# Opening of the block kernel: finer first loads, weight units 1–3 in column halves, ScalarE table warm-up and reordered root

A Trainium2 kernel in raw Bass, reviewed for correctness before it was run.

## The reference

~~~python
import math
import jax, jax.numpy as jnp
from jax import lax
import numpy as np
D_MODEL = 1024
BATCH = 1
SEQ = 256
DEPTH = 1
CHUNK = 64
CONV_WIDTH = 1024
CONV_K = 3
SSM_WIDTH = 512
SSM_GROUP = 16
SSM_GROUPS = SSM_WIDTH // SSM_GROUP
SSM_STATE = 64
DT_MIN = 1e-3
DT_MAX = 1e-1
N_BRANCHES = 2
IN_COLS = 3 * CONV_WIDTH + SSM_WIDTH + N_BRANCHES * D_MODEL
N_EXPERT_GROUPS = 4
EXPERTS_PER_GROUP = 8
N_EXPERTS = N_EXPERT_GROUPS * EXPERTS_PER_GROUP
EXPERT_FF = 512
TOP_K_INNER = 2
EPS = 1e-6
kernel_name = "hybrid_conv_s5_hiermoe_block"
def rms_norm(x, g):
    xf = x.astype(jnp.float32)
    y = xf * lax.rsqrt(jnp.mean(xf * xf, axis=-1, keepdims=True) + EPS)
    return (y * g.astype(jnp.float32)).astype(x.dtype)
def short_conv_branch(xc, bg, cg, conv_w, conv_b, w_out):
    v = cg * xc
    y = lax.conv_general_dilated(
        v, conv_w.astype(v.dtype), window_strides=(1,), padding=[(CONV_K - 1, 0)],
        dimension_numbers=("NWC", "WIO", "NWC"), feature_group_count=CONV_WIDTH)
    y = y + conv_b
    return (bg * y) @ w_out
def _ssm_combine(e1, e2):
    a1, s1 = e1
    a2, s2 = e2
    return a1 * a2, a2 * s1 + s2
def s5_branch(u, a_re, a_im, log_dt, b_re, b_im, c_re, c_im, d_skip, w_glu_a, w_glu_b):
    bsz, length, _ = u.shape
    f32 = jnp.float32
    uf = u.astype(f32).reshape(bsz, length, SSM_GROUPS, SSM_GROUP)
    lam = lax.complex(a_re.astype(f32), a_im.astype(f32))
    dt = jnp.exp(log_dt.astype(f32))[:, None]
    a_bar = jnp.exp(lam * dt)
    b = lax.complex(b_re.astype(f32), b_im.astype(f32))
    b_bar = ((a_bar - 1.0) / lam)[..., None] * b
    bu = lax.complex(jnp.einsum("gnh,blgh->blgn", b_bar.real, uf),
                     jnp.einsum("gnh,blgh->blgn", b_bar.imag, uf))
    a_seq = jnp.broadcast_to(a_bar[None, None], bu.shape)
    _, states = lax.associative_scan(_ssm_combine, (a_seq, bu), axis=1)
    y = (jnp.einsum("ghn,blgn->blgh", c_re.astype(f32), states.real)
         - jnp.einsum("ghn,blgn->blgh", c_im.astype(f32), states.imag))
    y = y.reshape(bsz, length, SSM_WIDTH) + d_skip.astype(f32) * u.astype(f32)
    y = jax.nn.gelu(y).astype(u.dtype)
    return (y @ w_glu_a) * jax.nn.sigmoid(y @ w_glu_b)
def hier_moe(h, w_route_group, b_route_group, w_route_expert, b_route_expert,
             w_gate, w_up, w_down):
    bsz, length, d = h.shape
    t = bsz * length
    hf = h.reshape(t, d)
    f32 = jnp.float32
    pg = jax.nn.softmax((hf @ w_route_group + b_route_group).astype(f32), axis=-1)
    pg_top, g_idx = lax.top_k(pg, 1)
    le = (hf @ w_route_expert + b_route_expert).astype(f32).reshape(t, N_EXPERT_GROUPS, EXPERTS_PER_GROUP)
    le_sel = jnp.take_along_axis(le, g_idx[:, :, None], axis=1)[:, 0]
    pe = jax.nn.softmax(le_sel, axis=-1)
    pe_top, e_idx = lax.top_k(pe, TOP_K_INNER)
    pe_top = pe_top / jnp.sum(pe_top, axis=-1, keepdims=True)
    weights = pg_top * pe_top
    expert_ids = g_idx * EXPERTS_PER_GROUP + e_idx
    combine = jnp.sum(jax.nn.one_hot(expert_ids, N_EXPERTS, dtype=f32) * weights[..., None], axis=1)
    out = jnp.zeros((t, d), f32)
    for e in range(N_EXPERTS):
        a = jax.nn.silu(hf @ w_gate[e]) * (hf @ w_up[e])
        out = out + combine[:, e:e + 1] * (a @ w_down[e]).astype(f32)
    return out.astype(h.dtype).reshape(bsz, length, d)
def setup_inputs(seed: int = 0) -> dict:
    key = jax.random.key(seed)
    ks = jax.random.split(key, 24)
    f32 = jnp.float32
    nrm = lambda k, shape, scale: jax.random.normal(k, shape, f32) * scale
    L_, D = DEPTH, D_MODEL
    G, N, H = SSM_GROUPS, SSM_STATE, SSM_GROUP
    return {
        "x": nrm(ks[0], (BATCH, SEQ, D), 1.0),
        "norm_mix": 1.0 + nrm(ks[1], (L_, D), 0.01),
        "w_in": nrm(ks[2], (L_, D, IN_COLS), D ** -0.5),
        "conv_w": nrm(ks[3], (L_, CONV_K, 1, CONV_WIDTH), CONV_K ** -0.5),
        "conv_b": nrm(ks[4], (L_, CONV_WIDTH), 0.01),
        "w_conv_out": nrm(ks[5], (L_, CONV_WIDTH, D), CONV_WIDTH ** -0.5),
        "ssm_a_re": -0.5 + nrm(ks[6], (L_, G, N), 0.01),
        "ssm_a_im": jnp.pi * jnp.arange(N, dtype=f32)[None, None, :] + nrm(ks[7], (L_, G, N), 0.01),
        "ssm_log_dt": jax.random.uniform(ks[8], (L_, G), f32, math.log(DT_MIN), math.log(DT_MAX)),
        "ssm_b_re": nrm(ks[9], (L_, G, N, H), (2 * H) ** -0.5),
        "ssm_b_im": nrm(ks[10], (L_, G, N, H), (2 * H) ** -0.5),
        "ssm_c_re": nrm(ks[11], (L_, G, H, N), (2 * N) ** -0.5),
        "ssm_c_im": nrm(ks[12], (L_, G, H, N), (2 * N) ** -0.5),
        "ssm_d": nrm(ks[13], (L_, SSM_WIDTH), 1.0),
        "w_glu_a": nrm(ks[14], (L_, SSM_WIDTH, D), SSM_WIDTH ** -0.5),
        "w_glu_b": nrm(ks[15], (L_, SSM_WIDTH, D), SSM_WIDTH ** -0.5),
        "gate_bias": nrm(ks[16], (L_, N_BRANCHES, D), 0.01),
        "w_o": nrm(ks[17], (L_, D, D), D ** -0.5),
        "norm_ffn": 1.0 + nrm(ks[18], (L_, D), 0.01),
        "w_route_group": nrm(ks[19], (L_, D, N_EXPERT_GROUPS), D ** -0.5),
        "b_route_group": nrm(ks[20], (L_, N_EXPERT_GROUPS), 0.01),
        "w_route_expert": nrm(ks[21], (L_, D, N_EXPERTS), D ** -0.5),
        "b_route_expert": nrm(ks[22], (L_, N_EXPERTS), 0.01),
        "w_gate": nrm(jax.random.fold_in(ks[23], 0), (L_, N_EXPERTS, D, EXPERT_FF), D ** -0.5),
        "w_up": nrm(jax.random.fold_in(ks[23], 1), (L_, N_EXPERTS, D, EXPERT_FF), D ** -0.5),
        "w_down": nrm(jax.random.fold_in(ks[23], 2), (L_, N_EXPERTS, EXPERT_FF, D), EXPERT_FF ** -0.5),
        "norm_final": 1.0 + nrm(jax.random.fold_in(ks[23], 3), (D,), 0.01),
    }
def reference(x, norm_mix, w_in, conv_w, conv_b, w_conv_out, ssm_a_re, ssm_a_im, ssm_log_dt,
              ssm_b_re, ssm_b_im, ssm_c_re, ssm_c_im, ssm_d, w_glu_a, w_glu_b, gate_bias, w_o,
              norm_ffn, w_route_group, b_route_group, w_route_expert, b_route_expert,
              w_gate, w_up, w_down, norm_final):
    bsz, length, d = x.shape
    c0, c1, c2, c3 = CONV_WIDTH, 2 * CONV_WIDTH, 3 * CONV_WIDTH, 3 * CONV_WIDTH + SSM_WIDTH
    for l in range(DEPTH):
        h = rms_norm(x, norm_mix[l])
        p = h @ w_in[l]
        xc, bg, cg, u, gl = p[..., :c0], p[..., c0:c1], p[..., c1:c2], p[..., c2:c3], p[..., c3:]
        gates = jax.nn.sigmoid(gl.reshape(bsz, length, N_BRANCHES, d) + gate_bias[l])
        ya = short_conv_branch(xc, bg, cg, conv_w[l], conv_b[l], w_conv_out[l])
        yb = s5_branch(u, ssm_a_re[l], ssm_a_im[l], ssm_log_dt[l], ssm_b_re[l], ssm_b_im[l],
                       ssm_c_re[l], ssm_c_im[l], ssm_d[l], w_glu_a[l], w_glu_b[l])
        mixed = gates[..., 0, :] * ya + gates[..., 1, :] * yb
        x = x + mixed @ w_o[l]
        h2 = rms_norm(x, norm_ffn[l])
        x = x + hier_moe(h2, w_route_group[l], b_route_group[l], w_route_expert[l],
                         b_route_expert[l], w_gate[l], w_up[l], w_down[l])
    return rms_norm(x, norm_final)
_drawn_inputs = setup_inputs
def setup_inputs(seed=0):
    import zlib
    import numpy as np
    out = dict(_drawn_inputs(seed))
    spreads = {}
    factors = {'conv_b': 3.541,
     'ssm_a_re': 64.0,
     'ssm_log_dt': 16.452,
     'ssm_b_re': 25.32,
     'ssm_b_im': 17.075,
     'ssm_c_im': 12.059,
     'gate_bias': 8.0,
     'norm_ffn': 2.712,
     'b_route_group': 3.612,
     'b_route_expert': 8.0,
     'norm_final': 34.49,
     'ssm_a_im': 4.196,
     'ssm_c_re': 8.0}
    for name, (base, spread) in spreads.items():
        noise = np.random.default_rng([zlib.crc32(name.encode()), seed]).standard_normal(out[name].shape)
        drawn = base * np.exp(spread * noise) if base else spread * noise
        out[name] = __import__('jax').numpy.asarray(drawn.astype(out[name].dtype))
    for name, factor in factors.items():
        out[name] = (out[name] * factor).astype(out[name].dtype)
    return out
~~~

## The kernel before

This version passed the check below.

Parts that the change does not touch are left out, as marked.

~~~python
from contextlib import ExitStack
import concourse.bass as bass
from concourse import mybir
D = 1024
T = 256
P = 128
KD = D // P
TB = T // P
SSM = 512
YB = SSM // P
GROUPS, STATE, GH = 32, 64, 16
ST = GROUPS * STATE // P
NEG, EG, NE = 4, 8, 32
FF = 512
KF = FF // P
EPS = 1e-6
UNIT = 4096
RING = 8
MIX_RING = 7
NEIGHBOURS = (RING, RING + 1, 3, 4, 5, 6, RING + 3, 0, 1, 2, MIX_RING, RING + 2)
MIX_UNITS = 17
U_PIECES = 4
U_BANKS = (4, 5, 6, 7)
SLOTS = 32
PACK = P // SLOTS
PACKS = NE // PACK
PACK_UNITS = 12
ROUNDS = T // SLOTS
OVER_AT = 2
HEAD = 3
LAST_COLUMNS = ((2, 0, 512), (3, 512, 256), (1, 768, 256))
LAST_DOWN = ((0, 0, 2), (0, 2, KF), (1, 0, KF), (2, 0, KF - 1), (2, KF - 1, KF))
def expert_units_in_order():
    units = [(0, "pair", w) for w in range(8)] + [(0, "rows", c) for c in range(KF)]
    for pk in range(1, PACKS - 1):
        units += [(pk, what, e) for what in ("gate", "up", "down") for e in range(PACK)]
    last = PACKS - 1
    units += [(last, "pair", w) for w in range(8)]
    return units + [(last, "columns", i) for i in range(len(LAST_DOWN))]
UNITS = expert_units_in_order()
TRANSFERS = [(v, 1) for v in range(PACK_UNITS + 2)]
# ... lines 42 to 44 left out
UNSELECTED = 1.0e4
TWO_PI = 6.283185307179586
PI_HI, PI_MID = 6.28125, 0.0019350051879882812
PI_LO = TWO_PI - PI_HI - PI_MID
ROUNDER = 12582912.0
PI_CLAMP = 3.1415925
EULER = 2.718281828459045
MASKED = -1.0e30
R_GMIX, R_ARE, R_AIM, R_LOGDT, R_CONVW, R_CONVB, R_GATEB, R_SSMD, R_GFFN, N_COLS = \
    0, 8, 24, 40, 56, 80, 88, 104, 108, 116
N_LOGITS = NEG + NE
STATES_KEPT = 6
GATE_LAG = 2
# ... lines 58 to 80 left out
def block_kernel(nc, x_in, x_columns, columns, mix, s5_b, s5_c, norm_ffn, route_w, route_b, first, middle, last_slices, last_left, last_third, last_most, last_least,
# ... lines 82 to 85 left out
    ALU = mybir.AluOpType
    ACT = mybir.ActivationFunctionType
    AX = mybir.AxisListType
    SCHEDULE = mixer_schedule()
    ctx = ExitStack()
    with ctx:
        def sb(name, shape, dt=f32):
            return ctx.enter_context(nc.sbuf_tensor(name, shape, dt))
        def sem(name):
            return ctx.enter_context(nc.semaphore(name))
# ... lines 96 to 118 left out
        most = sb("most", [P, 1], i32)
        def region(name, n, flat=None):
            if flat is None:
                flat = sb(name, [P, n])
            def view(at, *shape):
                size = 1
                for d in shape:
# ... lines 126 to 185 left out
        BT = s5_region(0, YB, 2, P)
        CT = s5_region(1024, 2, YB, P)
# ... lines 188 to 194 left out
        bank = [ctx.enter_context(nc.psum_tensor(f"bank{i}", [P, 512], f32)) for i in range(8)]
# ... lines 196 to 206 left out
        left_half = sem("left_half")
        right_half = sem("right_half")
        gate_half = sem("gate_half")
        fin_in = sem("fin_in")
        fin_psum = sem("fin_psum")
        fin_ready = sem("fin_ready")
        consts = sem("consts")
        pool_step = sem("pool_step")
        act_step = sem("act_step")
        dve_step = sem("dve_step")
        sumsq = sem("sumsq")
        meansq = sem("meansq")
        rstd = sem("rstd")
        x_cols_in = [sem(f"x_cols_in{i}") for i in range(U_PIECES)]
        u_in = [sem(f"u_in{i}") for i in range(U_PIECES)]
        h_raw_ready = sem("h_raw_ready")
        square_step = sem("square_step")
        square_psum = sem("square_psum")
        mean_ready = sem("mean_ready")
        root_ready = sem("root_ready")
        hT_ready = sem("hT_ready")
        dt_ready = sem("dt_ready")
        u_psum = sem("u_psum")
        u_ready = sem("u_ready")
        expo_ready = sem("expo_ready")
        rho_ready = sem("rho_ready")
        angle_ready = sem("angle_ready")
        sines_ready = sem("sines_ready")
        k_ready = sem("k_ready")
        ct_ready = sem("ct_ready")
        rot_ready = sem("rot_ready")
# ... lines 238 to 304 left out
        SLOT_ORDER = [RING, RING + 1] + [u % MIX_RING for u in range(MIX_UNITS - MIX_RING, MIX_UNITS - 2)] + \
# ... lines 306 to 309 left out
        LEFT, RIGHT, TOKENS = (len(SLOT_ORDER) - i for i in (3, 2, 1))
        HALF = UNIT // 2
        FURTHER = {LEFT: 1, RIGHT: 2, TOKENS: 3, PACK_UNITS: 1, PACK_UNITS + 1: 1}
        def slot_of(v):
            return SLOT_ORDER[v] if v < len(SLOT_ORDER) else NEIGHBOURS[v % len(NEIGHBOURS)]
        def transfer_of(v):
            return next((first, n) for first, n in TRANSFERS if first <= v < first + n)
        def units_before(pk, what=None):
            return sum(p < pk or (p == pk and what is not None and w in what) for p, w, _ in UNITS)
        def mix_slot(u):
            return slot_memory(u % MIX_RING)
        def transfers_to(slot, units):
            return sum(u % MIX_RING == slot for u in units if u != U_U)
        def last_mix_unit(slot):
            return max(u for u in range(MIX_UNITS) if u % MIX_RING == slot)
        def mix_loaded(eng, u):
            eng.wait_ge(loaded[u % MIX_RING], 16 * transfers_to(u % MIX_RING, range(u + 1)))
        def w8(u):
            return mix_slot(u).rearrange("p (k n) -> p k n", k=KD)
        U_U, U_PARTS, U_CO, U_GLU, U_WO = 0, {"x": 1, "b": 2, "c": 3, "ga": 4, "gb": 5}, 11, (13, 14), (15, 16)
        def glu_half(u):
            return mix_slot(u).rearrange("p (i k n) -> p i k n", i=2, k=4)
        PIECES = ((0, 0, 512, 4), (0, 512, 512, 5), (1, 0, 512, 6), (1, 512, 384, 7), (1, 896, 128, 0))
        TURNED_BANKS, LOGIT_BANKS, RANK_BANKS = (0, 1, 2, 3, 2), (3, 1), (3, 1)
        KEPT = 3
        LAST = len(PIECES) - 1
        def chunks(i):
            _, c0, n, _ = PIECES[i]
            return range(c0 // P, (c0 + n) // P)
        def turned_tokens(i):
            ks = chunks(i)
            return (x2T[:, 0:len(ks), :],
                    bank[TURNED_BANKS[i]][:, 0:len(ks) * P].rearrange("p (k t) -> p k t", t=P))
        ACT_BANK, Y_BANK, CO_BANKS = 0, 3, (0, 2, 1)
        def conv_bank(j):
# ... lines 345 to 353 left out
            part = slice(c0, c0 + n)
            return (h2[:, b, :, c0 // KD:(c0 + n) // KD].rearrange("p k q -> p q k"),
                    x_sb[:, b, part].rearrange("p (q k) -> p q k", k=KD),
                    g_ffn[:, part].rearrange("p (q k) -> p q k", k=KD))
        GATHER_PARTS, GATHER_BANKS = ((0,), (1, 2, 3), (4, 5, 6, 7)), (0, 2, 3)
        def gathered(part):
            ks = GATHER_PARTS[part]
            return (xT[:, ks[0]:ks[-1] + 1, :],
                    bank[GATHER_BANKS[part]][:, 0:len(ks) * P].rearrange("p (k s) -> p k s", k=len(ks)))
        def state(t):
            t %= STATES_KEPT
            return s_first[:, t] if t < 4 else s_more[:, t - 4]
        block = ctx.enter_context(nc.Block())
        @block.sync
        def _(sp):
            sp.dma_start(cols[:], columns[:]).then_inc(cols_in, 16)
            def first_piece(c):
                sp.dma_start(w8(U_U)[:, 2 * c:2 * c + 2, :].rearrange("p k n -> p (k n)"),
                             mix[U_U, :, 1024 * c:1024 * c + 1024]).then_inc(u_in[c], 16)
            for c in range(U_PIECES):
                sp.dma_start(x_raw[:, 2 * c:2 * c + 2, :].rearrange("p k t -> p (k t)"), x_columns[c]).then_inc(x_cols_in[c], 16)
                if c == 0:
                    first_piece(0)
            for c in range(1, U_PIECES):
                first_piece(c)
            for u in range(1, MIX_UNITS):
                if u == 4:
                    sp.dma_start(BT.rearrange("p b i n -> p (b i n)"), s5_b[:]).then_inc(b_in, 16)
                    sp.dma_start(c_raw.rearrange("p i t h -> p (i t h)"), s5_c[:]).then_inc(c_in, 16)
                if u == 5:
                    sp.dma_start(wr.rearrange("p k n -> p (k n)"), route_w[:]).then_inc(route_in, 16)
                    sp.dma_start(br[:], route_b[:]).then_inc(route_in, 16)
                if u >= MIX_RING:
                    sp.wait_ge(units_used, u - MIX_RING + 1)
                sp.dma_start(mix_slot(u), mix[u]).then_inc(loaded[u % MIX_RING], 16)
            gate_v = w_gate[0].rearrange("e (p k) n -> p e (k n)", p=P)
            up_v = w_up[0].rearrange("e (p k) n -> p e (k n)", p=P)
            down_v = w_down[0].rearrange("e (p c) n -> p e (c n)", p=P)
            def expert_source(pk, what, part):
                if what == "pair":
                    return first[part] if pk == 0 else last_slices[part // 4, :, UNIT * (part % 4):UNIT * (part % 4) + UNIT]
# ... lines 395 to 400 left out
            def load_expert_units(v, n):
# ... lines 402 to 410 left out
                sp.dma_start(all_slots[:, place:place + n, :].rearrange("p i n -> p (i n)"),
                             rows[:, UNIT * (at % 4):UNIT * (at % 4 + n)]).then_inc(slots[taken[0]][1], 16)
            def load_expert_unit(v):
                dst, landed = slots[slot_of(v)]
                src = expert_source(*UNITS[v])
                if v >= len(SLOT_ORDER):
                    assert slot_of(v - len(SLOT_ORDER)) == slot_of(v)
                    sp.wait_ge(expert_units, v - len(SLOT_ORDER) + 1)
                elif slot_of(v) == RING + 3:
                    sp.wait_ge(glu_psum, 2 * KD)
                elif slot_of(v) == MIX_RING:
                    sp.wait_ge(mixed_ready, KD)
                elif slot_of(v) < RING:
                    sp.wait_ge(units_used, last_mix_unit(slot_of(v)) + 1)
                sp.dma_start(dst[:, 0:src.shape[1]], src).then_inc(landed, 16)
            def load_left():
                dst, landed = slots[slot_of(LEFT)]
                src = expert_source(*UNITS[LEFT])
                sp.wait_ge(left_half, 1)
                sp.dma_start(dst[:, 0:HALF], src[:, 0:HALF]).then_inc(landed, 16)
                sp.wait_ge(wo_psum, KEPT)
                sp.dma_start(dst[:, HALF:UNIT], src[:, HALF:UNIT]).then_inc(landed, 16)
            def load_right():
                dst, landed = slots[slot_of(RIGHT)]
# ... lines 435 to 437 left out
                sp.wait_ge(right_half, 1)
                sp.dma_start(dst[:, 0:at], src[:, 0:at]).then_inc(landed, 16)
                load_second_tokens()
                sp.wait_ge(wo_psum, LAST)
                sp.dma_start(dst[:, HALF:HALF + at], src[:, HALF:HALF + at]).then_inc(landed, 16)
                sp.wait_ge(wo_psum, LAST + 1)
                sp.dma_start(dst.rearrange("p (h n) -> p h n", h=2)[:, :, at:HALF],
                             src.rearrange("p (h n) -> p h n", h=2)[:, :, at:HALF]).then_inc(landed, 16)
            def load_tokens_part(c0, c1):
                dst, landed = slots[slot_of(TOKENS)]
                sp.dma_start(dst[:, c0:c1], expert_source(*UNITS[TOKENS])[:, c0:c1]).then_inc(landed, 16)
            def pieces_kept(n):
                sp.wait_ge(sumsq, n)
# ... lines 451 to 468 left out
            def load_halves(v):
# ... lines 470 to 472 left out
                sp.wait_ge(gate_half, first_unit + 1)
                sp.dma_start(dst[:, HALF:UNIT], src[:, HALF:UNIT]).then_inc(landed, 16)
                sp.wait_ge(expert_units, first_unit + 1)
                sp.dma_start(dst[:, at:HALF], src[:, at:HALF]).then_inc(landed, 16)
            def over_load():
                with sp.Fori(1, ROUNDS) as rnd:
                    with sp.If(most_r > rnd * SLOTS):
                        with sp.Fori(0, PACKS) as it:
                            base = ((rnd - 1) * PACKS + it + 1) * PACK_UNITS
                            sp.wait_ge(over_units, base)
                            for w in range(PACK_UNITS):
# ... lines 484 to 487 left out
                                sp.dma_start(slots[w % (2 * PACK)][0].rearrange("p (e n) -> p e n", e=1),
                                             view[:, bass.ds(it * PACK + e, 1), :]).then_inc(landed, 16)
            sp.wait_ge(s_ready, ST)
            sp.wait_ge(q_used, ST)
# ... lines 492 to 523 left out
        def _(pool):
# ... lines 525 to 533 left out
            nc.gpsimd.affine_select(out=ident[:], in_=ident[:], compare_op=ALU.not_equal, fill=1.0, base=0,
                                    pattern=[[-1, P]], channel_multiplier=1).then_inc(consts, 1)
            nc.gpsimd.memset(minus_one[:], -1.0)
            pool.wait_ge(cols_in, 16)
            nc.gpsimd.tensor_tensor(dt_t[:], eul[:], cols[:, R_LOGDT:R_LOGDT + ST], ALU.pow).then_inc(dt_ready, 1)
            nc.gpsimd.memset(ones16[:], 1.0)
            nc.gpsimd.memset(v_sb, 0.0)
            nc.gpsimd.memset(lowT[:, 1], 0.0)
            nc.gpsimd.memset(highT[:, 1], 0.0)
            nc.gpsimd.memset(lowT[:, 0], 1.0)
            nc.gpsimd.memset(highT[:, 0], 1.0).then_inc(consts, 1)
            pool.wait_ge(expo_ready, 1)
            nc.gpsimd.tensor_tensor(s5c[:, 2, :], eul[:], s5c[:, 1, :], ALU.pow).then_inc(rho_ready, 1)
# ... lines 547 to 588 left out
            def norm_factor(b):
                pool.wait_ge(meansq, 1 + b)
                nc.gpsimd.tensor_tensor(stat[:, 4 + b:5 + b], stat[:, 2 + b:3 + b], halfneg[:, 0:1], ALU.pow).then_inc(rstd, 1)
            pool.wait_ge(ffn_in, 16)
            times_gain(0)
            times_gain(1)
            norm_factor(0)
            times_gain(2)
            times_gain(3)
            times_gain(LAST)
            norm_factor(1)
            route_weights()
            for b in range(TB):
                pool.wait_ge(meansq, 1 + TB + b)
                nc.gpsimd.tensor_tensor(stat[:, 4 + b:5 + b], stat[:, 2 + b:3 + b], halfneg[:, 0:1], ALU.pow).then_inc(rstd, 1)
        @block.scalar
        def _(act):
            steps = [0]
            def link(ins):
                steps[0] += 1
                ins.then_inc(act_step, 1)
                act.wait_ge(act_step, steps[0])
            act.wait_ge(cols_in, 16)
            for k in range(KD):
                if k % 2 == 0:
                    act.wait_ge(x_cols_in[k // 2], 16)
                nc.scalar.activation(h_raw[:, k, :], x_raw[:, k, :], ACT.Copy,
                                     scale=cols[:, R_GMIX + k:R_GMIX + k + 1]).then_inc(h_raw_ready, 1)
            act.wait_ge(angle_ready, 1)
            nc.scalar.activation(s5c[:, 5, :], s5c[:, 4, :], ACT.Sin)
            nc.scalar.activation(s5c[:, 6, :], s5c[:, 4, :], ACT.Sin, scale=0.5).then_inc(sines_ready, 1)
            act.wait_ge(mean_ready, 1)
            nc.scalar.activation(rstd_row, mean_row, ACT.Sqrt).then_inc(root_ready, 1)
            def main(what, n):
                if what == "x":
                    act.wait_ge(xbc_psum, 3 * n + 1)
                    if n >= 2:
                        act.wait_ge(z_ready, n - 1)
                    nc.scalar.activation(xs[:, n % 2, :], bank[ACT_BANK][:, 0:T], ACT.Copy).then_inc(xs_ready, 1)
                elif what == "ga":
                    act.wait_ge(ga_psum, n + 1)
                    nc.scalar.activation(mixed[:, n, :], bank[gate_bank("ga", n)][:, 0:T], ACT.Sigmoid,
                                         bias=cols[:, R_GATEB + n:R_GATEB + n + 1]).then_inc(ga_ready, 1)
                elif what == "gb":
                    act.wait_ge(gb_psum, n + 1)
                    nc.scalar.activation(gate_b[:, n, :], bank[gate_bank("gb", n)][:, 0:T], ACT.Sigmoid,
                                         bias=cols[:, R_GATEB + KD + n:R_GATEB + KD + n + 1]).then_inc(gb_ready, 1)
            def gelu(b):
                act.wait_ge(ypre_ready, b + 1)
# ... lines 638 to 652 left out
            def square_piece(i):
# ... lines 654 to 657 left out
                nc.scalar.activation(x2_junk[:, 0:n], x_sb[:, b, c0:c0 + n], ACT.Square,
                                     accum_out=stat[:, 6 + i:7 + i]).then_inc(sumsq, 1)
            def keep_turned(i):
                act.wait_ge(x2T_psum, i + 1)
                nc.scalar.activation(*turned_tokens(i), ACT.Copy).then_inc(x2T_act, 1)
            def norm_block(b, pieces):
                act.wait_ge(rstd, 1 + b)
                act.wait_ge(xg_pool, pieces)
                nc.scalar.activation(h2[:, b], h2[:, b], ACT.Copy, scale=stat[:, 4 + b:5 + b]).then_inc(h2_ready, 1)
            def keep_x2(i):
                b, c0, n, to = PIECES[i]
                act.wait_ge(x2_ready, i + 1)
                nc.scalar.activation(bank[to][:, 0:n], x_sb[:, b, c0:c0 + n], ACT.Copy).then_inc(x2_kept, 1)
            for i in range(KEPT):
                square_piece(i)
# ... lines 673 to 685 left out
            def keep_weights(o, done, from_bank):
                act.wait_ge(wselT_psum[o], done)
                nc.scalar.activation(wselT, bank[from_bank][:, 0:TB * P].rearrange("p (b t) -> p b t", b=TB),
                                     ACT.Copy).then_inc(wselT_ready[o], 1)
            def expert_pack(o, done, gate_used, routing=False):
                for part in range(2):
# ... lines 692 to 695 left out
                    act.wait_ge(gather_psum[o], done * 3 - 2 + part)
                    nc.scalar.activation(*gathered(part), ACT.Copy).then_inc(xT_act[o], 1)
                if routing:
                    keep_weights(o, done, 2)
# ... lines 700 to 704 left out
                nc.scalar.activation(actT, bank[0][:].rearrange("p (c s) -> p c s", c=KF),
                                     ACT.Copy).then_inc(actT_ready[o], 1)
                act.wait_ge(down_psum[o], done * 2 - 1)
                nc.scalar.activation(y_sb[:, 0:512], bank[2][:], ACT.Copy).then_inc(y_act[o], 1)
            def over_experts():
                with act.Fori(1, ROUNDS) as rnd:
# ... lines 711 to 718 left out
            for pk in range(OVER_AT):
                expert_pack(0, pk + 1, gate_used(pk), routing=pk == 0)
                if pk == 1:
                    for h in range(2):
                        act.wait_ge(fin_psum, h + 1)
                        nc.scalar.activation(g_fin[:, 512 * h:512 * h + 512], bank[h][:], ACT.Copy).then_inc(fin_ready, 1)
            act.wait_ge(most_ready, 1)
            most_r = act.value_load(most[0:1, 0:1], min_val=0, max_val=T)
# ... lines 727 to 733 left out
            for part, (_, at, n) in enumerate(LAST_COLUMNS):
                for b in range(TB):
                    i = TB * part + b
                    act.wait_ge(moe_psum, i + 1)
                    nc.scalar.activation(junk[:, i, 0:n], bank[4 + 2 * b + at // 512][:, at % 512:at % 512 + n], ACT.Square,
                                         accum_out=stat[:, 6 + i:7 + i]).then_inc(sumsq, 1)
            for b in range(TB):
                act.wait_ge(rstd, 3 + b)
                act.wait_ge(fg_ready, b + 1)
                nc.scalar.activation(o_sb[:, b, 0:512], o_sb[:, b, 0:512], ACT.Copy, scale=stat[:, 4 + b:5 + b]).then_inc(out_act, 1)
        @block.vector
        def _(dve):
            steps = [0]
            def link(ins):
                steps[0] += 1
                ins.then_inc(dve_step, 1)
                dve.wait_ge(dve_step, steps[0])
            V = nc.vector
            for piece in range(U_PIECES):
                dve.wait_ge(x_cols_in[piece], 16)
                raw = x_raw[:, 2 * piece:2 * piece + 2, :].rearrange("p k t -> p (k t)")
                V.tensor_tensor(squares[:, piece], raw, raw, ALU.mult).then_inc(square_step, 1)
                if piece >= 1:
                    dve.wait_ge(square_step, 2 * piece)
                    V.tensor_tensor(square_sum, squares[:, 0] if piece == 1 else square_sum, squares[:, piece], ALU.add)\
                        .then_inc(square_step, 1)
            dve.wait_ge(square_step, 2 * U_PIECES - 1)
            V.tensor_tensor(square_sum[:, 0:T], square_sum[:, 0:T], square_sum[:, T:2 * T], ALU.add).then_inc(square_step, 1)
            dve.wait_ge(cols_in, 16)
            dve.wait_ge(dt_ready, 1)
            are, aim = cols[:, R_ARE:R_ARE + ST], cols[:, R_AIM:R_AIM + ST]
            def c(i):
                return s5c[:, i, :]
            V.tensor_tensor(c(1), are, dt_t[:], ALU.mult).then_inc(expo_ready, 1)
            link(V.tensor_tensor(c(3), aim, dt_t[:], ALU.mult))
# ... lines 769 to 773 left out
            dve.wait_ge(square_psum, 1)
            V.tensor_scalar(mean_row, bank[1][:, 0:T], 1.0 / D, EPS, ALU.mult, ALU.add).then_inc(mean_ready, 1)
            link(V.tensor_tensor(c(8), are, are, ALU.mult))
            link(V.tensor_tensor(c(9), aim, aim, ALU.mult))
            link(V.tensor_tensor(c(8), c(8), c(9), ALU.add))
            link(V.reciprocal(c(9), c(8)))
            def inverse_root():
                off = square_sum[:, T:2 * T]
                dve.wait_ge(root_ready, 1)
                link(V.reciprocal(rstd_row, rstd_row))
                link(V.tensor_tensor(off, rstd_row, rstd_row, ALU.mult))
# ... lines 785 to 787 left out
            def normed_tokens():
                dve.wait_ge(h_raw_ready, KD)
                for piece in range(U_PIECES):
                    V.tensor_tensor(hT[:, 2 * piece:2 * piece + 2, :], h_raw[:, 2 * piece:2 * piece + 2, :],
                                    rstd_row.unsqueeze(1).to_broadcast([P, 2, T]), ALU.mult).then_inc(hT_ready, 2)
            inverse_root()
            normed_tokens()
# ... lines 795 to 808 left out
            link(V.tensor_tensor(c(15), c(12), c(9), ALU.mult))
            V.tensor_scalar(s5c[:, 12:14, :], s5c[:, 14:16, :], -1.0, None, ALU.mult).then_inc(k_ready, 1)
            for n in range(YB):
                dve.wait_ge(u_psum, n + 1)
                V.tensor_tensor(uT[:, n, :], bank[U_BANKS[n]][:, 0:T], rstd_row, ALU.mult).then_inc(u_ready, 1)
            def conv(j):
                s = j % 2
# ... lines 816 to 824 left out
                dve.wait_ge(z_ready, j + 1)
            dve.wait_ge(consts, 2)
            def power(i, k, tbl):
                return tbl[:, i, :, k:k + 1]
# ... lines 829 to 936 left out
            def add_share(i, to, b, earlier, done):
                dve.wait_ge(sumsq, i + 1)
                dve.wait_ge(left_ready, earlier)
                V.tensor_scalar(stat[:, to:to + 1], stat[:, 6 + i:7 + i], 1.0 / D, stat[:, b:b + 1], ALU.mult, ALU.add).then_inc(done, 1)
            def route(b):
                def scalar(i):
# ... lines 943 to 968 left out
            def first_block_selected():
# ... lines 970 to 976 left out
                V.tensor_tensor(sel[:, 0], slot_no[:].unsqueeze(1).to_broadcast(shape),
                                rank[:, 0, first_experts].unsqueeze(2).to_broadcast(shape), ALU.is_equal).then_inc(first_sel, 1)
            def second_block_selected():
                shape = [P, PACK, SLOTS]
# ... lines 981 to 1015 left out
            def exponents():
                V.tensor_tensor(rcol(0, NEG), lg[:, :, 0:NEG], per_token(rs[:, 0, :], NEG), ALU.subtract).then_inc(expin_ready, 1)
                V.tensor_tensor(rs[:, 8, :], top[:, :, 1], top[:, :, 0], ALU.subtract).then_inc(expin_ready, 1)
            def expert_pack(o, done, number, rank_of, weight_of, weighted=None, whole=True):
                shape = [P, TB, PACK, SLOTS]
                if weighted is None:
                    V.tensor_tensor(sel, number.unsqueeze(1).unsqueeze(1).to_broadcast(shape),
                                    rank_of.unsqueeze(3).to_broadcast(shape), ALU.is_equal).then_inc(sel_ready[o], 1)
                else:
                    count_most()
# ... lines 1026 to 1031 left out
                dve.wait_ge(sel_ready[o], done)
                V.tensor_tensor(wsel, sel, weight_of.unsqueeze(3).to_broadcast(shape), ALU.mult).then_inc(wsel_ready[o], 1)
                if weighted is None:
                    dve.wait_ge(gather_psum[o], done * 3)
# ... lines 1036 to 1050 left out
            def over_experts():
                V.tensor_scalar(over_no, slot_no[:], float(SLOTS), None, ALU.add).then_inc(over_slots, 1)
                with dve.Fori(1, ROUNDS) as rnd:
                    with dve.If(most_r > rnd * SLOTS):
                        with dve.Fori(0, PACKS) as it:
                            dve.wait_ge(over_slots, rnd)
                            experts = bass.ds(it * PACK, PACK)
                            expert_pack(1, (rnd - 1) * PACKS + it + 1, over_no, rank[:, :, experts], weight[:, :, experts])
                        V.tensor_scalar(over_no, over_no, float(SLOTS), None, ALU.add).then_inc(over_slots, 1)
            for pk in range(OVER_AT):
                main_pack(pk)
# ... lines 1062 to 1091 left out
                share(2, b)
            dve.wait_ge(fg_ready, 2 * TB)
            for b in range(TB):
                dve.wait_ge(rstd, 3 + b)
                V.tensor_scalar(o_sb[:, b, 512:768], o_sb[:, b, 512:768], stat[:, 4 + b:5 + b], None, ALU.mult)
                V.scalar_tensor_tensor(o_sb[:, b, 768:D], bank[4 + 2 * b + 1][:, 256:512], stat[:, 4 + b:5 + b], g_fin[:, 768:D],
                                       ALU.mult, ALU.mult).then_inc(out_dve, 1)
        @block.tensor
        def _(pe):
            pe.sem_inc(over_units, PACK_UNITS)
            MM = nc.tensor.matmul
            def keep_clock(to, n):
                for _ in range(n):
                    MM(bank[to][:, 0:P], ident[:], ident[:], start=True, stop=True)
            pe.wait_ge(consts, 1)
            keep_clock(1, 7)
            owed = [0]
            def project(dst, w, n, rhs, done, kn=KD, arrives=None):
                for k in range(kn):
                    if arrives is not None:
                        pe.wait_ge(arrives, k + 1)
                    ins = MM(dst, w[:, k, n * P:(n + 1) * P], rhs[:, k, :], start=k == 0, stop=k == kn - 1)
                    if k == 0 and owed[0]:
                        ins.then_inc(units_used, owed[0])
                        owed[0] = 0
                return ins.then_inc(done, 1)
            for k in range(KD):
                if k % 2 == 0:
                    pe.wait_ge(u_in[k // 2], 16)
                pe.wait_ge(h_raw_ready, k + 1)
                for n in range(YB):
                    ins = MM(bank[U_BANKS[n]][:, 0:T], w8(U_U)[:, k, n * P:(n + 1) * P], h_raw[:, k, :],
                             start=k == 0, stop=k == KD - 1)
                    if k == KD - 1:
                        ins.then_inc(u_psum, 1)
                if k == 3:
                    pe.wait_ge(square_step, 2 * U_PIECES)
                    MM(bank[1][:, 0:T], ones[:], square_sum[:, 0:T], start=True, stop=True).then_inc(square_psum, 1)
            owed[0] += 1
            def main(what, n):
                if what == "co":
                    if n == 0:
                        pe.wait_ge(ga_ready, KD)
# ... lines 1135 to 1159 left out
                    if n + GATE_LAG < KD:
                        pe.wait_ge(xs_ready, n + GATE_LAG + 1)
                    elif n + GATE_LAG == KD:
                        pe.wait_ge(gb_ready, n)
                    else:
                        pe.wait_ge(ga_ready, n)
                    dst, done = bank[gate_bank(what, n)][:, 0:T], ga_psum
                else:
                    if n + GATE_LAG < KD:
                        pe.wait_ge(ga_ready, n + 1)
                    elif n + GATE_LAG == KD:
                        pe.wait_ge(z_ready, KD - 1)
                    else:
                        pe.wait_ge(gb_ready, n)
                    dst, done = bank[gate_bank(what, n)][:, 0:T], gb_psum
                mix_loaded(pe, unit)
                project(dst, w8(unit), n % 4, hT, done, arrives=hT_ready if (what, n) == ("x", 0) else None)
                if n % 4 == 3:
                    owed[0] += 1
            def row_tile(q):
                return slice(32 * q, 32 * q + 32)
            def scan_in(b):
                if b == 0:
                    pe.wait_ge(b_in, 16)
                    pe.wait_ge(u_ready, YB)
                else:
                    pe.wait_ge(bu_used, 4 * b)
                for i in range(2):
                    for q in range(4):
                        ins = MM(bank[4 + q][:, i * T:(i + 1) * T], BT[row_tile(q), b, i, :], uT[row_tile(q), b, :],
                                 start=True, stop=True)
                ins.then_inc(bu_psum, 4)
# ... lines 1192 to 1272 left out
            pe.wait_ge(member_ready, 1)
            MM(bank[RANK_BANKS[0]][:, 0:NE], upper16[:], member[:, 0, :], start=True, stop=True).then_inc(rank_psum, 1)
            project_out(3, range(4, KD))
            route_product(2, slice(0, 3))
# ... lines 1277 to 1283 left out
            route_product(LAST)
            MM(bank[7][:], ident[:], x_sb[:, 1, 512:D], start=True, stop=True).then_inc(residual_psum, 1)
            def part_of(k):
                return GATHER_PARTS.index(next(p for p in GATHER_PARTS if k in p))
# ... lines 1288 to 1303 left out
            MM(bank[RANK_BANKS[1]][:, 0:NE], ones16[:], member[:, 0, :], start=True, stop=False)
            MM(bank[RANK_BANKS[1]][:, 0:NE], upper16[:], member[:, 1, :], start=False, stop=True).then_inc(rank_psum, 1)
            def expert_view(slot, n):
                return slots[slot][0][:, 0:PACK * n].rearrange("p (e n) -> p e n", e=PACK)
# ... lines 1308 to 1499 left out
            def spread_gain():
                pe.wait_ge(fin_in, 16)
                for h in range(2):
                    MM(bank[h][:], ones[0:1, :], g_fin[0:1, 512 * h:512 * h + 512], start=True, stop=True).then_inc(fin_psum, 1)
                pe.wait_ge(fin_ready, 2)
            pe.wait_ge(h2_ready, TB)
# ... lines 1506 to 1517 left out
            last_down()
def in_tiles(w, tiles, columns):
    return w.reshape(tiles, P, columns).transpose(1, 0, 2).reshape(P, tiles * columns)
def laid_out(inputs):
# ... lines 1522 to 1524 left out
        return vector.reshape(-1, P).T
    log_dt = np.repeat(one["ssm_log_dt"].reshape(ST, 2).T, STATE, axis=0)
    columns = np.concatenate([column(one["norm_mix"]), column(one["ssm_a_re"]), column(one["ssm_a_im"]), log_dt,
                              column(one["conv_w"]), column(one["conv_b"]), column(one["gate_bias"]),
                              column(one["ssm_d"]), column(one["norm_ffn"])], axis=1)
    def in_part(c0):
        return in_tiles(one["w_in"][:, c0:c0 + 512], KD, 512)
    def conv_out(h):
        return in_tiles(one["w_conv_out"][:, 512 * h:512 * h + 512], KD, 512)
    def glu(h):
        return np.concatenate([in_tiles(one[w][:, 512 * h:512 * h + 512], YB, 512) for w in ("w_glu_b", "w_glu_a")], axis=1)
    def out_columns(h):
        return in_tiles(one["w_o"][:, 512 * h:512 * h + 512], KD, 512)
    def by_quarters(half):
        return half.reshape(P, 2, 4, 4, P).transpose(0, 1, 3, 2, 4).reshape(P, UNIT)
    parts = [0, D, 2 * D, 3 * D + SSM, 3 * D + SSM + D]
    mix = np.stack([in_part(3 * D)] + [in_part(c0 + 512 * half) for half in range(2) for c0 in parts]
                   + [conv_out(0), conv_out(1), glu(0), glu(1), out_columns(0), by_quarters(out_columns(1))])
    s5_b = np.zeros((4, 2, GH, YB, 2, 2, STATE), np.float32)
    s5_c = np.zeros((2, STATE, 2, ST, 2, GH), np.float32)
    for i, part in enumerate(("re", "im")):
        b_of = one["ssm_b_" + part].reshape(YB, 4, 2, STATE, GH)
        c_of = one["ssm_c_" + part].reshape(ST, 2, GH, STATE)
        for g in range(2):
            s5_b[:, g, :, :, i, g, :] = b_of[:, :, g].transpose(1, 3, 0, 2)
            s5_c[g, :, i, :, g, :] = c_of[:, g].transpose(2, 0, 1)
    route_w = np.concatenate([one["w_route_group"], one["w_route_expert"]], axis=1)
    route_b = np.tile(np.concatenate([one["b_route_group"], one["b_route_expert"]]), (P, 1))
    def pack_of(name, pk, parts_of):
        w = one[name][pk * PACK:(pk + 1) * PACK]
        return w.reshape(PACK, P, parts_of, -1).transpose(2, 1, 0, 3)
    pairs = np.stack([pack_of("w_up", 0, KD), pack_of("w_gate", 0, KD)], axis=2).reshape(KD, P, UNIT)
# ... lines 1557 to 1562 left out
    left, third, fourth = last[..., :512], last[..., 512:768], last[..., 768:]
    def in_rows(piece):
        return piece.transpose(1, 0, 2, 3).reshape(P, -1)
    x_columns = one["x"].reshape(T, U_PIECES, 2, P).transpose(1, 3, 2, 0).reshape(U_PIECES, P, 2 * T)
# ... lines 1567 to 1572 left out
def kernel(**inputs):
# ... lines 1574 to 1578 left out
    for name, laid in laid_out(inputs).items():
        a = np.ascontiguousarray(laid)
        arrays[f"in_{name}"] = a
        args.append(nc.dram_tensor(f"in_{name}", a.shape, mybir.dt.from_np(a.dtype), kind="ExternalInput").ap())
    args.append(nc.dram_tensor("out_dram", (1, T, D), mybir.dt.float32, kind="ExternalOutput").ap())
# ... lines 1584 to 1587 left out
~~~

## The change

The change shortens the start of the kernel. The first token and weight pieces are split so that ScalarE and TensorE can begin on one k-tile, and `cols` is loaded from the ScalarE queue. Mixer units 1, 2 and 3 are laid out and loaded in two column halves, so the first projections need only half a unit. ScalarE warms up its tables with small dummy activations and computes the root of the mean square before the S5 sines, with two fewer clock-keeping matmuls at the start.

~~~diff
--- before.py
+++ after.py
@@ -19,8 +19,9 @@
 MIX_RING = 7
 NEIGHBOURS = (RING, RING + 1, 3, 4, 5, 6, RING + 3, 0, 1, 2, MIX_RING, RING + 2)
 MIX_UNITS = 17
 U_PIECES = 4
+HALVED = (1, 2, 3)
 U_BANKS = (4, 5, 6, 7)
 SLOTS = 32
 PACK = P // SLOTS
 PACKS = NE // PACK
@@ -218,8 +219,12 @@
         meansq = sem("meansq")
         rstd = sem("rstd")
         x_cols_in = [sem(f"x_cols_in{i}") for i in range(U_PIECES)]
         u_in = [sem(f"u_in{i}") for i in range(U_PIECES)]
+        x_first_in = sem("x_first_in")
+        u_first_in = sem("u_first_in")
+        early_in = [sem(f"early_in{u}") for u in HALVED]
+        table_ready = sem("table_ready")
         h_raw_ready = sem("h_raw_ready")
         square_step = sem("square_step")
         square_psum = sem("square_psum")
         mean_ready = sem("mean_ready")
@@ -325,8 +330,10 @@
         def mix_loaded(eng, u):
             eng.wait_ge(loaded[u % MIX_RING], 16 * transfers_to(u % MIX_RING, range(u + 1)))
         def w8(u):
             return mix_slot(u).rearrange("p (k n) -> p k n", k=KD)
+        def columns_of(u, n):
+            return mix_slot(u).rearrange("p (h k n) -> p h k n", h=2, k=KD)[:, n // 2, :, (n % 2) * P:(n % 2) * P + P]
         U_U, U_PARTS, U_CO, U_GLU, U_WO = 0, {"x": 1, "b": 2, "c": 3, "ga": 4, "gb": 5}, 11, (13, 14), (15, 16)
         def glu_half(u):
             return mix_slot(u).rearrange("p (i k n) -> p i k n", i=2, k=4)
         PIECES = ((0, 0, 512, 4), (0, 512, 512, 5), (1, 0, 512, 6), (1, 512, 384, 7), (1, 896, 128, 0))
@@ -365,19 +372,29 @@
             return s_first[:, t] if t < 4 else s_more[:, t - 4]
         block = ctx.enter_context(nc.Block())
         @block.sync
         def _(sp):
-            sp.dma_start(cols[:], columns[:]).then_inc(cols_in, 16)
-            def first_piece(c):
-                sp.dma_start(w8(U_U)[:, 2 * c:2 * c + 2, :].rearrange("p k n -> p (k n)"),
-                             mix[U_U, :, 1024 * c:1024 * c + 1024]).then_inc(u_in[c], 16)
-            for c in range(U_PIECES):
-                sp.dma_start(x_raw[:, 2 * c:2 * c + 2, :].rearrange("p k t -> p (k t)"), x_columns[c]).then_inc(x_cols_in[c], 16)
-                if c == 0:
-                    first_piece(0)
-            for c in range(1, U_PIECES):
-                first_piece(c)
-            for u in range(1, MIX_UNITS):
+            def tokens(k, n, landed):
+                sp.dma_start(x_raw[:, k:k + n, :].rearrange("p k t -> p (k t)"),
+                             x_columns[k // 2, :, T * (k % 2):T * (k % 2) + T * n]).then_inc(landed, 16)
+            def weights(k, n, landed):
+                sp.dma_start(w8(U_U)[:, k:k + n, :].rearrange("p k n -> p (k n)"),
+                             mix[U_U, :, 512 * k:512 * k + 512 * n]).then_inc(landed, 16)
+            tokens(0, 1, x_first_in)
+            weights(0, 1, u_first_in)
+            tokens(1, 1, x_cols_in[0])
+            weights(1, 1, u_in[0])
+            tokens(2, 2, x_cols_in[1])
+            weights(2, 2, u_in[1])
+            tokens(4, 2, x_cols_in[2])
+            tokens(6, 2, x_cols_in[3])
+            weights(4, 2, u_in[2])
+            weights(6, 2, u_in[3])
+            for u in HALVED:
+                sp.dma_start(mix_slot(u)[:, 0:HALF], mix[u, :, 0:HALF]).then_inc(early_in[HALVED.index(u)], 16)
+            for u in HALVED:
+                sp.dma_start(mix_slot(u)[:, HALF:UNIT], mix[u, :, HALF:UNIT]).then_inc(loaded[u % MIX_RING], 16)
+            for u in range(HALVED[-1] + 1, MIX_UNITS):
                 if u == 4:
                     sp.dma_start(BT.rearrange("p b i n -> p (b i n)"), s5_b[:]).then_inc(b_in, 16)
                     sp.dma_start(c_raw.rearrange("p i t h -> p (i t h)"), s5_c[:]).then_inc(c_in, 16)
                 if u == 5:
@@ -607,19 +624,26 @@
             def link(ins):
                 steps[0] += 1
                 ins.then_inc(act_step, 1)
                 act.wait_ge(act_step, steps[0])
+            act.dma_start(cols[:], columns[:]).then_inc(cols_in, 16)
+            act.wait_ge(consts, 1)
+            nc.scalar.activation(stat[:, 0:2], halfneg[:], ACT.Copy).then_inc(table_ready, 1)
             act.wait_ge(cols_in, 16)
             for k in range(KD):
-                if k % 2 == 0:
+                if k == 0:
+                    act.wait_ge(x_first_in, 16)
+                elif k == 1 or k % 2 == 0:
                     act.wait_ge(x_cols_in[k // 2], 16)
                 nc.scalar.activation(h_raw[:, k, :], x_raw[:, k, :], ACT.Copy,
                                      scale=cols[:, R_GMIX + k:R_GMIX + k + 1]).then_inc(h_raw_ready, 1)
+            act.wait_ge(table_ready, 1)
+            nc.scalar.activation(stat[:, 2:3], minus_one[:, 0:1], ACT.Sqrt, scale=-1.0)
+            act.wait_ge(mean_ready, 1)
+            nc.scalar.activation(rstd_row, mean_row, ACT.Sqrt).then_inc(root_ready, 1)
             act.wait_ge(angle_ready, 1)
             nc.scalar.activation(s5c[:, 5, :], s5c[:, 4, :], ACT.Sin)
             nc.scalar.activation(s5c[:, 6, :], s5c[:, 4, :], ACT.Sin, scale=0.5).then_inc(sines_ready, 1)
-            act.wait_ge(mean_ready, 1)
-            nc.scalar.activation(rstd_row, mean_row, ACT.Sqrt).then_inc(root_ready, 1)
             def main(what, n):
                 if what == "x":
                     act.wait_ge(xbc_psum, 3 * n + 1)
                     if n >= 2:
@@ -749,8 +773,10 @@
                 ins.then_inc(dve_step, 1)
                 dve.wait_ge(dve_step, steps[0])
             V = nc.vector
             for piece in range(U_PIECES):
+                if piece == 0:
+                    dve.wait_ge(x_first_in, 16)
                 dve.wait_ge(x_cols_in[piece], 16)
                 raw = x_raw[:, 2 * piece:2 * piece + 2, :].rearrange("p k t -> p (k t)")
                 V.tensor_tensor(squares[:, piece], raw, raw, ALU.mult).then_inc(square_step, 1)
                 if piece >= 1:
@@ -1103,21 +1129,23 @@
             def keep_clock(to, n):
                 for _ in range(n):
                     MM(bank[to][:, 0:P], ident[:], ident[:], start=True, stop=True)
             pe.wait_ge(consts, 1)
-            keep_clock(1, 7)
+            keep_clock(1, 5)
             owed = [0]
             def project(dst, w, n, rhs, done, kn=KD, arrives=None):
                 for k in range(kn):
                     if arrives is not None:
                         pe.wait_ge(arrives, k + 1)
-                    ins = MM(dst, w[:, k, n * P:(n + 1) * P], rhs[:, k, :], start=k == 0, stop=k == kn - 1)
+                    ins = MM(dst, w[:, k, n * P:(n + 1) * P] if w.shape[2] > P else w[:, k, :], rhs[:, k, :], start=k == 0, stop=k == kn - 1)
                     if k == 0 and owed[0]:
                         ins.then_inc(units_used, owed[0])
                         owed[0] = 0
                 return ins.then_inc(done, 1)
             for k in range(KD):
-                if k % 2 == 0:
+                if k == 0:
+                    pe.wait_ge(u_first_in, 16)
+                elif k == 1 or k % 2 == 0:
                     pe.wait_ge(u_in[k // 2], 16)
                 pe.wait_ge(h_raw_ready, k + 1)
                 for n in range(YB):
                     ins = MM(bank[U_BANKS[n]][:, 0:T], w8(U_U)[:, k, n * P:(n + 1) * P], h_raw[:, k, :],
@@ -1171,10 +1199,13 @@
                         pe.wait_ge(z_ready, KD - 1)
                     else:
                         pe.wait_ge(gb_ready, n)
                     dst, done = bank[gate_bank(what, n)][:, 0:T], gb_psum
-                mix_loaded(pe, unit)
-                project(dst, w8(unit), n % 4, hT, done, arrives=hT_ready if (what, n) == ("x", 0) else None)
+                if unit in HALVED and n < 2:
+                    pe.wait_ge(early_in[HALVED.index(unit)], 16)
+                else:
+                    mix_loaded(pe, unit)
+                project(dst, columns_of(unit, n % 4) if unit in HALVED else w8(unit), n % 4, hT, done, arrives=hT_ready if (what, n) == ("x", 0) else None)
                 if n % 4 == 3:
                     owed[0] += 1
             def row_tile(q):
                 return slice(32 * q, 32 * q + 32)
@@ -1536,10 +1567,13 @@
     def out_columns(h):
         return in_tiles(one["w_o"][:, 512 * h:512 * h + 512], KD, 512)
     def by_quarters(half):
         return half.reshape(P, 2, 4, 4, P).transpose(0, 1, 3, 2, 4).reshape(P, UNIT)
+    def by_halves(unit):
+        return unit.reshape(P, KD, 2, 256).transpose(0, 2, 1, 3).reshape(P, UNIT)
     parts = [0, D, 2 * D, 3 * D + SSM, 3 * D + SSM + D]
-    mix = np.stack([in_part(3 * D)] + [in_part(c0 + 512 * half) for half in range(2) for c0 in parts]
+    mix = np.stack([in_part(3 * D)] + [by_halves(in_part(c0)) for c0 in parts[:len(HALVED)]]
+                   + [in_part(c0) for c0 in parts[len(HALVED):]] + [in_part(c0 + 512) for c0 in parts]
                    + [conv_out(0), conv_out(1), glu(0), glu(1), out_columns(0), by_quarters(out_columns(1))])
     s5_b = np.zeros((4, 2, GH, YB, 2, 2, STATE), np.float32)
     s5_c = np.zeros((2, STATE, 2, ST, 2, GH), np.float32)
     for i, part in enumerate(("re", "im")):
~~~

## The check

The check is the build for the chip, then a run in the instruction-level simulator with its race detector on. The run must end, and the outputs must be finite and agree with the reference within bounds. The ways it can end:

A. it passes
B. a data race: two accesses to the same memory (SBUF, PSUM or DRAM) that nothing orders, a PSUM bank conflict among them
C. a semaphore race: a wait that different increments can meet, or an increment or clear that is not ordered with a wait and can change what the wait sees
D. deadlock or hang: instructions wait on each other for ever, whether the build finds the cycle, the simulator stops, or the run times out
E. NaN or inf turns up in an output or on the way
F. wrong values: finite, but they differ from the reference by more than the check allows
G. a read of memory that was never written or still holds another tile's data, or an access out of bounds
H. the build refuses the kernel: no space, an operand or instruction that the hardware rules do not allow, or a check of the builder such as low-precision accumulation
I. the chip stops the program with an error

## The review, before the run

**Halved units.** `by_halves` turns `(KD, 512)` into `(2, KD, 256)`. `columns_of` reads it as `p (h k n)` with `h=2`, at `[:, n // 2, :, (n % 2) * P:...]`, so the layouts agree.
- Columns n = 0, 1 lie in elements 0..2047, which `early_in` covers. Columns n = 2, 3 lie in 2048..4095, which `mix_loaded` covers.
- `loaded[u % MIX_RING]` still gets 16 once per unit, so `transfers_to` and the later expert counts hold.
- The order of `mix` is unchanged: U, then five parts of half 0, then five of half 1.
- `project` takes `w[:, k, :]` only when the last dimension is 128. The visible `w8` and `glu_half` views have 512.

**Split first pieces.** `tokens(0,1)` and `tokens(1,1)` read `x_columns[0]` at 0:256 and 256:512. The weights use `512 * k`.
- ScalarE waits `x_first_in` for k = 0 and `x_cols_in[0]` for k = 1. TensorE does the same with `u_first_in` and `u_in[0]`.
- VectorE waits for both token semaphores before it squares piece 0. Each new semaphore has one DMA and reaches 16 once. Safe.

**`cols` on the ScalarE queue.** It is one DMA, with the same `cols_in` target of 16 for Pool, ScalarE and VectorE. Safe.

**Reordered root.** ScalarE now waits for `mean_ready` before `angle_ready`. `mean_ready` needs `square_psum`, which TensorE issues at k == 3 from `h_raw_ready` 4 and `square_step` 8. ScalarE has by then issued every `h_raw` copy. VectorE waits for `root_ready` only after it gives `mean_ready`. A cycle would need a hidden `sines_ready` wait before `mean_ready`; those few lines look like the angle reduction.

**Scratch in `stat`.** The dummies write columns 0:2 and 2:3. VectorE's visible later writes follow `sumsq` increments that ScalarE issues afterwards, so those writes are ordered. `halfneg[:]` must be two wide and written before `consts` reaches 1. Both are plausible, but the lines are not shown.

**Dummy Sqrt input: least trusted.** ScalarE runs `nc.scalar.activation(stat[:, 2:3], minus_one[:, 0:1], ACT.Sqrt, scale=-1.0)`. Pool writes `minus_one` with `nc.gpsimd.memset(minus_one[:], -1.0)`, which stands after the `affine_select` that carries the first `then_inc(consts, 1)`. That memset has no increment of its own. The first later Pool increments are `dt_ready`, then the second `consts`.

Before this Sqrt, ScalarE's waits are:
- `consts` >= 1, which fires when `ident` is done, one instruction before the memset;
- `cols_in`, its own DMA;
- `x_first_in` and `x_cols_in`, both from sync-queue DMAs;
- `table_ready`, its own Copy.

None of them follows the memset. `mean_ready` would, through VectorE's `dve.wait_ge(dt_ready, 1)`, but it is waited for one line later. `angle_ready` now also comes later. `act.wait_ge(table_ready, 1)` orders the Copy into `stat[:, 0:2]`, which this Sqrt does not read, so it guards nothing here.

In simulated time the memset will have finished long before eight token copies are done. The value read is therefore −1, the root is 1, and neither NaN nor a wrong result is likely. The access pair is still an unordered write and read across engines. A detector that goes by semaphore order should report it. Waiting for `consts` 2, or reading `stat[:, 0:1]`, would close it.

**Clock-keeping.** Five matmuls instead of seven into bank 1 change no dependency.

Chances: A 13, B 77, C 1, D 3, E 1, F 1, G 2, H 2, I 0.

Forecast: B

## The result

The version failed with a data race.

~~~text
RaceCondition: Single-core race (core 0)
READ(minus_one) without proper synchronization with prior op WRITE(minus_one) which is Pool instruction #11, but this READ is only synchronized with Pool instructions through #10.
Prior Instruction I-309 :  PL Memset out=[dt.float32@minus_one_set:[[2, 128], [1, 2]]] mode=Const constant=3212836864 
Current Instruction I-441 : ACT Activation wait:S[table_ready]>=1 out=[dt.float32@stat_set+2:[[12, 128], [1, 1]]] in=[dt.float32@minus_one_set:[[2, 128], [1, 1]], 0, -1, 0] func=ActivationFunctionType.Sqrt 
~~~

## The repair

A later version passed the same check. Against the failing version:

~~~diff
--- before.py
+++ after.py
@@ -631,19 +631,19 @@
             act.wait_ge(cols_in, 16)
             for k in range(KD):
                 if k == 0:
                     act.wait_ge(x_first_in, 16)
                 elif k == 1 or k % 2 == 0:
                     act.wait_ge(x_cols_in[k // 2], 16)
                 nc.scalar.activation(h_raw[:, k, :], x_raw[:, k, :], ACT.Copy,
                                      scale=cols[:, R_GMIX + k:R_GMIX + k + 1]).then_inc(h_raw_ready, 1)
             act.wait_ge(table_ready, 1)
-            nc.scalar.activation(stat[:, 2:3], minus_one[:, 0:1], ACT.Sqrt, scale=-1.0)
+            nc.scalar.activation(stat[:, 2:3], ident[:, 0:1], ACT.Sqrt)
             act.wait_ge(mean_ready, 1)
             nc.scalar.activation(rstd_row, mean_row, ACT.Sqrt).then_inc(root_ready, 1)
             act.wait_ge(angle_ready, 1)
             nc.scalar.activation(s5c[:, 5, :], s5c[:, 4, :], ACT.Sin)
             nc.scalar.activation(s5c[:, 6, :], s5c[:, 4, :], ACT.Sin, scale=0.5).then_inc(sines_ready, 1)
             def main(what, n):
                 if what == "x":
                     act.wait_ge(xbc_psum, 3 * n + 1)
                     if n >= 2:
~~~

## Why

The fault is one operand of the ScalarE table warm-up that the change adds:

`nc.scalar.activation(stat[:, 2:3], minus_one[:, 0:1], ACT.Sqrt, scale=-1.0)`

Pool writes `minus_one`. In its stream the `affine_select` that finishes `ident` carries `.then_inc(consts, 1)`. The next instruction is `nc.gpsimd.memset(minus_one[:], -1.0)`, which carries no increment. The first increment that can vouch for that memset is the one on the `ALU.pow` that ends in `.then_inc(dt_ready, 1)`. The second increment of `consts` comes later still.

Before the Sqrt, ScalarE's stream waits as follows:
- `act.wait_ge(consts, 1)` is met when the `affine_select` completes, one Pool instruction before the memset.
- `cols_in` belongs to a DMA that ScalarE itself issues.
- `x_first_in` and the `x_cols_in` semaphores belong to loads that the sync queue starts without any wait on Pool.
- `table_ready` comes from ScalarE's own Copy of `halfneg`.

So the newest Pool work that ScalarE is known to follow is the `affine_select`. The message says the same in numbers: the READ "is only synchronized with Pool instructions through #10", and the WRITE is "Pool instruction #11". The printed constant 3212836864 is 0xBF800000, which is -1.0 in fp32, so #11 is this memset. The printed wait on the reader, `table_ready` >= 1, comes from ScalarE's Copy and so says nothing about the memset.

A path to the memset exists, but one line too late. VectorE passes `dve.wait_ge(dt_ready, 1)` before it raises `mean_ready`, and ScalarE waits for `mean_ready` only after the dummy Sqrt.

The repair changes that one line. It reads `ident[:, 0:1]` and drops `scale=-1.0`. The last write to `ident` that is printed is the `affine_select` itself, which raises `consts` to 1, and `act.wait_ge(consts, 1)` stands earlier in ScalarE's stream. The writer of the operand is therefore ordered before the read by an increment on the writing instruction.

The negative scale turned -1 into a root argument of 1. The `affine_select` fills 1.0 on the diagonal, and an identity's column 0 holds a single 1 and zeros, whose roots are finite. This cures the fault: the cross-engine pair on `minus_one` no longer exists on this line. The repaired version passed the same check.

The rest of the change has no part in the fault. The halved units, the split first loads, `cols` on the ScalarE queue, the earlier root and the shorter `keep_clock` all stand in the repaired version. So do the first dummy, which reads `halfneg` behind the same `consts` wait, and the write to `stat[:, 2:3]`. The wait on `table_ready` is also still there, but it is not what orders the new operand.

Two other repairs would fit the evidence but were not run. One waits for `consts` at 2, which holds the warm-up until Pool has passed its `cols_in` wait and several memsets. The other reads `stat[:, 0:1]`, keeps the negative scale, and relies on `table_ready`.

This report is all that is printed of the failing run, and it does not show what value the Sqrt would have read.

## On a chip

Nothing but time would order the two on a chip: the Trainium skill's page "Trainium Architecture — The Big Picture" says that engines run in parallel and synchronize only through semaphores. By the code, real harm is unlikely, because the memset directly follows the `affine_select` while ScalarE still has eight token copies to do, and the Sqrt looks like a warm-up: the printed reads of `stat[:, 2:3]` wait for `meansq`, by which VectorE should have written it again. No chip run is shown.

## The review in hindsight

The review was right and named the exact pair. The deciding step was to ask which Pool instruction carries the increment: "which fires when `ident` is done, one instruction before the memset". It then listed every wait ahead of the Sqrt and showed that none follows the memset, and that `mean_ready`, which would, is waited for one line later. It also saw that `table_ready` guards an operand this Sqrt does not read, which is the wait the tool printed on the reader.

Its other suspicions, the width of `halfneg`, a hidden wait on `sines_ready` and the scratch columns of `stat`, are settled, as far as this check goes, by the later version, which keeps those lines and passed. Its two proposed cures are plausible but not run. Reading `stat[:, 0:1]` would have to keep `scale=-1.0`: `halfneg` serves as the exponent of an inverse root, so the copied value is presumably negative.

## What to carry to other kernels

When a new instruction borrows a constant that another engine writes, find the instruction that carries the increment and check that it is a compute instruction or a drain, and that the constant's write is that instruction or an earlier compute instruction of the same engine. A wait for `consts` at 1 covers at most what stands up to the first increment, and a memset one line below is outside it. Check each operand of a warm-up instruction too: its result may not matter, but its read still has to be ordered. A wait on the engine's own earlier compute instruction adds no order against what a different engine wrote.
